# A change to a kernel

A Trainium2 kernel in raw Bass. Each change is traced through the code before it is run; then its result is given, and at the end why.

## The inputs

From the reference program:

~~~python
D_MODEL = 2048
BATCH = 1
SEQ = 256
DEPTH = 1
D_MIX = D_MODEL
D_SSD = D_MIX // 2
SSD_HEAD_DIM = 64
SSD_HEADS = D_SSD // SSD_HEAD_DIM
SSD_GROUPS = 2
SSD_HEADS_PER_GROUP = SSD_HEADS // SSD_GROUPS
SSD_STATE = 128
SSD_CONV = 5
SSD_CHUNK = 128
SSD_CONV_DIM = D_SSD + 2 * SSD_GROUPS * SSD_STATE
D_POOL = D_MIX - D_SSD
POOL_WINDOWS = (2, 4, 8, 16)
POOL_GROUPS = len(POOL_WINDOWS)
POOL_GROUP_DIM = D_POOL // POOL_GROUPS
D_IN_PROJ = D_SSD + SSD_CONV_DIM + 2 * SSD_HEADS + D_POOL
D_FF = 5632
FFN_CONV = 3
D_PLE = 256
EPS = 1e-6
F32 = jnp.float32
DEPTH_2 = 2
N_MIXERS = 2
N_FOX_LAYERS = (DEPTH_2 + 1) // 2
N_RET_LAYERS = DEPTH_2 // 2
FOX_HEAD_DIM = 128
FOX_HEADS = D_MODEL // FOX_HEAD_DIM
FOX_WIDTH = FOX_HEADS * FOX_HEAD_DIM
FOX_BLOCK = 128
FOX_IN_COLS = 4 * FOX_WIDTH + FOX_HEADS
RET_QK_DIM = 256
RET_HEADS = D_MODEL // RET_QK_DIM
RET_V_DIM = 2 * RET_QK_DIM
RET_QK_WIDTH = RET_HEADS * RET_QK_DIM
RET_V_WIDTH = RET_HEADS * RET_V_DIM
RET_CHUNK = 128
def setup_inputs(seed=0):
    out = dict(first_inputs(seed))
    for name, value in second_inputs(seed + 1).items():
        if name != "x":
            out[name + "_2"] = value
    return out
def setup_inputs(seed=0):
    import zlib
    import numpy as np
    out = dict(_drawn_inputs(seed))
    spreads = {}
    factors = {'mix_norm_pre': 2.675,
     'mix_norm_post': 3.727,
     'ssd_conv_b': 3.243,
     'ssd_norm': 5.015,
     'ffn_norm_pre': 3.505,
     'ffn_norm_post': 4.981,
     'ffn_conv_b': 5.13,
     'ple_norm_pre': 8.0,
     'ple_norm_post': 5.334,
     'fox_q_gain_2': 8.0,
     'fox_k_gain_2': 8.0,
     'ssd_d': 4.978}
    for name, (base, spread) in spreads.items():
        noise = np.random.default_rng([zlib.crc32(name.encode()), seed]).standard_normal(out[name].shape)
        drawn = base * np.exp(spread * noise) if base else spread * noise
        out[name] = __import__('jax').numpy.asarray(drawn.astype(out[name].dtype))
    for name, factor in factors.items():
        out[name] = (out[name] * factor).astype(out[name].dtype)
    return out
~~~

## The kernel

This version passes the check below. Parts that the changes do not touch are left out, as marked.

~~~python
import itertools
from collections import namedtuple
from contextlib import ExitStack
import numpy as np
import concourse.bass as bass
from concourse import mybir
F32 = mybir.dt.float32
FR = mybir.dt.float32r
ALU = mybir.AluOpType
ACT = mybir.ActivationFunctionType
AX = mybir.AxisListType.X
T = 256
D = 2048
KT = D // 128
# ... lines 15 to 23 left out
STARTS = [(0, 1), (1, 1), (2, 1), (3, 1), (4, 4), (8, 4), (12, 4)]
# ... lines 25 to 36 left out
for _name, _n in (("ident", 128), ("ones", 128), ("tri_up", 256), ("tri_lo", 256),
# ... lines 38 to 41 left out
def shape_constants():
# ... lines 43 to 51 left out
    parts = {"ident": np.eye(128, dtype=np.float32), "ones": one, "tri_up": np.hstack([up, one]),
# ... lines 53 to 57 left out
    for g, k in enumerate((2, 4, 8, 16)):
# ... lines 59 to 66 left out
Block = namedtuple("Block", "kind arg operand form cols tile tiles")
Use = namedtuple("Use", "mat col k0 n cols block first last part", defaults=("",))
SUMS = ("pair_sums", "full_sums")
COMBINED = (0, 1, 2, 3)
EARLY = ((0, 1, 2, 3), (0, 1))
def plan(combined, lead, between):
    turns = [(j, p) for j in range(2) for p in range(11) if p not in combined]
    groups, at = [], lead
    for p, n in zip(combined, between):
        groups.append((p, *turns[at:at + n]))
        at += n
    return turns[:lead], groups, turns[at:]
PLANS = ((plan((0, 1, 2, 3), 2, (2, 2, 2, 2)), plan((0, 1, 2, 3), 2, (2, 2, 2, 2))), (plan((0, 1), 6, (2, 2)), plan((0, 1), 4, (2, 2))))
IN_PAIRS = (0, 1)
MIXES = ()
def layout():
    uses, placed, count = [], [], {"tile": 0, "step": 0}
    def begin(kind, arg, operand, form="turned", cols=256):
        n = 2 if cols >= 256 else 1
        b = Block(kind, arg, operand, form, cols, count["tile"], n)
        count["tile"] += n
        return b
    def place(u, phase, step):
        placed.append((u, phase, u, count["step"], step))
        count["step"] += 1
    def late(u, *step):
        place(u, 0, step)
    def use(b, mat, col, k0, n, first=True, last=True):
        uses.append(Use(mat, col, k0, n, b.cols, b, first, last))
        if last:
            place(len(uses) - 1, 1, (b.kind, b))
        return len(uses) - 1
    def block(kind, arg, operand, mat, col, ks, form="turned", cols=256):
        b = begin(kind, arg, operand, form, cols)
        for k0, n in ks:
            u = use(b, mat, col, k0, n, (k0, n) == ks[0], (k0, n) == ks[-1])
        return u
    def side_by_side(*blocks, form="turned", cols=256):
        pair = [begin(kind, arg, operand, form, cols) for kind, arg, operand, _, _ in blocks]
        full = [(k, 1024 // cols) for k in range(0, 16, 1024 // cols)]
        for k in full:
# ... lines 108 to 113 stand in the diff
                placed[i] = (u, 2, v0, seq, step)
    def natural_out(kind, operand, mat, ks, last, ahead=None, lag=LAG, lead=2):
        first, rest = ks[:len(ks) - last], ks[len(ks) - last:]
        pair = []
        for c in range(2):
            b = begin(kind, c, operand, "natural", 512)
            pair.append(b)
            for k in first:
                u = use(b, mat, 512 * c, *k, first=k == ks[0], last=False)
        flush(u)
        for c in range(2):
            for k in rest:
                use(pair[c], mat, 512 * c, *k, first=False, last=k == ks[-1])
        block(kind, 2, operand, mat, 1024, ks, "natural", 512)
        if ahead is None:
            return block(kind, 3, operand, mat, 1536, ks, "natural", 512)
        return skewed(kind, 3, operand, mat, 1536, ks, ahead, lag, lead)
    def paired_out(kind, operand, mat, k, *plans, mixes=()):
        begun = len(uses) - 1
        for c, (start, groups, end) in zip((0, 2), plans):
            pair = [begin(kind, c + j, operand, "natural", 512) for j in range(2)]
            touched = set()
            def plain(j, p):
                first, last = j not in touched, j == 1 and (1, p) == end[-1]
                touched.add(j)
                use(pair[j], mat, 512 * (c + j), k + 2 * p, 2, first, last)
            def part(name, row, col, first, last=False):
                uses.append(Use(mat, 512 * (c + col), row, 1, 1024, pair[0], first, last, name))
                return len(uses) - 1
            for piece in start:
                plain(*piece)
            for p, *between in groups:
                first, last, row = p == groups[0][0], p == groups[-1][0], k + 2 * p
                a = part("upper", row, 0, first)
                late(max(a - 7, begun + 2) if k else a - 7, "sums", a)
                part("lower", row + 1, 0, first)
                for piece in between[:1]:
                    plain(*piece)
                part("pair_sums", row, 0, first)
                d = part("full_sums", row, 0, first, last)
                for piece in between[1:]:
# ... lines 155 to 167 left out
    def pairs(*k0):
        return [(k, 2) for k in k0]
    def skewed(kind, arg, operand, mat, col, ks, after, lag=LAG, lead=2):
        b = begin(kind, arg, operand, "skew", 512)
        n = len(ks)
        behind = 0
        for i, k in enumerate(ks):
            u = use(b, mat, col, *k, first=i == 0, last=i == n - 1)
# ... lines 176 to 178 left out
                behind += 1
            for i_, half in todo:
                late(u, "skew", b, u - i + i_, half)
                for step in after.get((i_, half), ()):
                    late(u, *step)
        return u
    full = [(k, 4) for k in range(0, 16, 4)]
    nat = [(k, 2) for k in range(0, 16, 2)]
    place(-1, 0, ("start",))
    for i in range(4):
        late(i, "load_natural", i)
        late(i + 4, "x_squares", i)
    late(7, "x_factor")
    late(13, "hot")
    late(11, "x_row")
    late(10, "x_row_out")
    late(4, "load_par")
    late(6, "load_con")
    late(14, "load_counts")
    xa0 = ("xa", 0)
    for c, col in ((8, 2048), (10, 2304), (0, 1024), (2, 1280), (4, 1536), (6, 1792)):
        e = block("conv", c, xa0, "w_in", col, STARTS if c == 8 else full)
        d, cuts = {8: 5, 10: 3}.get(c, 1), (0, 3, 5)
        late(e + d, "conv_scale", c)
        for i, (lo, hi) in enumerate(zip(cuts, cuts[1:])):
            late(e + d + 1 + i, "conv_taps", c, lo, hi)
        late(e + d + len(cuts), "conv_silu", c)
        if c == 10:
            late(e + 8, "make_cb")
            late(e + 9, "mask_cb")
        if c == 0:
            e = block("dt", 0, xa0, "w_in", 2560, [(0, 16)], "stacked", cols=32)
            late(e + 3, "dt_turn")
            late(e + 6, "cums")
            for h in range(16):
                t = e + (7 if h else 8) + 19 * (h // 2) // 4 + 2 * (h % 2)
                late(t, "decay", h)
                late(t + 1, "decay_args", h)
                late(t + 2, "decay_exp", h)
                late(t + 3, "head_w", h)
                late(t + 5, "head_out", h)
# ... lines 220 to 233 stand in the diff
        if c in (2, 6):
            n = e + (3 if c == 6 else 6)
# ... lines 236 to 244 stand in the diff
                              {(6, 1): [("rms_turn", 0, 0)], (7, 1): [("rms_turn", 0, 1)]})
    late(n + 4, "load_post", 0)
    late(n + 11, "load_x_again")
    m = ends["mix"]
    place(m, 4, ("rms", 0))
    place(m, 4, ("gate_pads",))
    for i in range(4, 8):
        place(m + i - 3, 4, ("rms_quad", 0, i))
    place(m + 8, 4, ("h_column", 0))
    place(m + 9, 4, ("h_row",))
    n = len(uses)
    late(n + 9, "load_p")
    late(n + 19, "split_p")
    for half in range(2):
        for q in range(11):
            f = 22 * half + 2 * q
            v = None
            if f == 0:
                e, v = side_by_side(("gate", 0, ("xa", 1), "w_ffn_up", 0), ("val", 0, ("xa", 1), "w_ffn_up", FF))
            else:
                e = block("gate", f, ("xa", 1), "w_ffn_up", 128 * f, full)
            d = {0: 8, 2: 4}.get(f, 2)
            late(e + d, "gate_scale", f)
            late(e + d + 1, "gate_taps", f)
            late(e + d + 2, "gate_gelu", f)
            e = v or block("val", f, ("xa", 1), "w_ffn_up", FF + 128 * f, full)
            d = {0: 9, 2: 3}.get(f, 1)
            late(e + d, "val_scale", f)
            late(e + d + 1, "val_gate", f)
            late(e + d + 2, "val_high", f)
            late(e + d + 3, "val_low", f)
            if half in IN_PAIRS and q in EARLY[half]:
                mix(e + d + 5, half, q)
        ends["up", half] = len(uses) - 1
        if half in IN_PAIRS:
            ends["down", half] = paired_out(f"down{half}", ("ff",), "w_ffn_down", 22 * half, *PLANS[half], mixes=MIXES if half else ())
        else:
            ends["down", half] = natural_out(f"down{half}", ("ff",), "w_ffn_down", pairs(*range(22 * half, 22 * half + 22, 2)), 3)
    d = ends["down", 1]
    late(d - 50, "load_post", 1)
    place(d, 4, ("rms", 1))
    for c in range(4):
        u = block("ple", c, ("p",), "w_ple", 512 * c, [(0, 2)], "natural", 512)
    ends["ple"] = u
    late(u + 4, "load_post", 2)
    for i, n in enumerate((2, 2, 3, 4, 5, 6, 7, 8)):
# ... lines 291 to 293 left out
    block("pgate", 2, ("xa", 2), "w_ple_gate", 1024, nat, "natural", 512)
# ... lines 295 to 299 left out
    for g in range(4):
        def gates(i):
            e = block("fgate", (g, i), xa3, "fox_w_in", 3 * D + 512 * g + 128 * i, full)
            late(e + 1, "fgate_silu", g, i)
        def values():
# ... lines 305 to 311 left out
            block("fv", g, xa3, "fox_w_in", 2 * D + 512 * g, nat, "natural", 512)
        def normed(w, col):
            e = block(w, g, xa3, "fox_w_in", col + 512 * g, nat, "natural", 512)
# ... lines 315 to 317 left out
        def heads(e, attend):
            for i, (n, late_by) in enumerate(zip((4, 5, 7, 8), attend)):
# ... lines 320 to 324 left out
        if g < 3:
            values()
            if g == 0:
                late(len(uses) + 30, "load_rows", 0)
                e = block("forget", 0, xa3, "fox_w_in", 4 * D, [(0, 16)], "stacked", cols=16)
# ... lines 330 to 344 left out
    for half in range(2):
        for h in range(4 * half, 4 * half + 4):
# ... lines 347 to 354 left out
            else:
                block("rv", h, xa4, "ret_w_in", 2 * D + 512 * h, nat, "natural", 512)
            e = block("rq", h, xa4, "ret_w_in", 256 * h, full)
            late(e + 1, "rq_turn", h)
            e = block("rk", h, xa4, "ret_w_in", D + 256 * h, full)
            late(e + 1, "rk_turn", h)
            for n, step in enumerate(("ret_scores", "ret_values", "ret_stats", "ret_norm")):
                late(e + 2 + n, step, h)
            e = block("rgate", h, xa4, "ret_w_in", 4 * D + 512 * h, nat, "natural", 512)
# ... lines 364 to 385 left out
    def of(self, *name):
        return self.sem, self.known[name] if self.known else 1
# ... lines 388 to 393 left out
        self.engine, self.passed = engine, {}
    def wait_ge(self, sem, n):
        if n > self.passed.get(sem.name, 0):
            self.engine.wait_ge(sem, n)
            self.passed[sem.name] = n
# ... lines 399 to 404 left out
def pieces_in_order(x):
    mats = {"w_in": x["w_in"][0], "w_out": x["w_out"][0], "w_ffn_up": x["w_ffn_up"][0],
# ... lines 407 to 412 left out
    for i, s in enumerate(layout()[0]):
        if s.part in SUMS:
            continue
        k = slice(128 * s.k0, 128 * (s.k0 + s.n))
# ... lines 417 to 421 left out
def block_kernel(nc, a, out):
# ... lines 423 to 427 left out
    with ExitStack() as ctx:
# ... lines 429 to 433 left out
        hT = sb("hT", [128, KT, T])
        with nc.sbuf_tensor("wide", [128, 2 * KT * T], F32) as wide:
            pass
        xa = sb("xa", [128, KT, 2 * T], FR)
# ... lines 438 to 443 left out
        S1 = sb("S1", [128, 16, T])
# ... lines 445 to 460 left out
        rows = sb("rows", [128, 2 * T], FR)
        bank = [ctx.enter_context(nc.psum_tensor(f"bank{i}", [128, 512], F32)) for i in range(8)]
# ... lines 463 to 469 left out
        par_in, con_in, counts_in, x_again, p_in, post_in, rows_in, stored = (
            semaphore(n) for n in ("par", "con", "counts", "x_again", "p", "post", "rows", "stored"))
# ... lines 472 to 478 left out
        def cc(name):
            return con[:, CCOL[name]:CCOL[name] + (128 if name in ("ident", "ones") else 256)]
# ... lines 481 to 484 left out
        ident, ones, up, lo = cc("ident"), cc("ones"), cc("tri_up"), cc("tri_lo")
# ... lines 486 to 495 left out
        xnat = flat(S2[:, 0:8, :]).rearrange("p (s c) -> p s c", s=2)
        cbm = [flat(S1[:, 12:15, :]), flat(S1[:, 8:11, :])]
# ... lines 498 to 515 left out
        q_t = [S1[:, i, :] for i in range(4)]
        k_t = [S1[:, 4 + i, :] for i in range(4)]
        g_t = [S1[:, 8 + i, :] for i in range(4)]
        v_t = flat(S1[:, 12:16, :]).rearrange("p (s c) -> p s c", s=2)
# ... lines 520 to 524 left out
        qk_t = {"fq": flat(S1[:, 0:4, :]), "fk": flat(S1[:, 4:8, :])}
# ... lines 526 to 543 left out
        sn = flat(S1[:, :, :]).rearrange("p (s c) -> p s c", s=2)
# ... lines 545 to 570 left out
        def operand(op, k):
            if op[0] == "xa":
                return xa[:, k, :]
            return xt({"xb": k, "pin": 16 + 2 * (op[-1] % 2) + k if op[0] == "pin" else 0, "p": 22 + k, "ff": k % 22,
                          "fox": k, "ret": k % 16}[op[0]])
        tile_of = {(s.block.kind, s.block.arg): s.block.tile for s in uses}
        start_of = {s.block: u for u, s in reversed(list(enumerate(uses)))}
        by_act = {b.tile + j for b in {s.block for s in uses} if b.kind in ("ple", "pgate", "fv", "rv", "rgate") + (() if 0 in IN_PAIRS else ("down0",)) for j in range(b.tiles)}
        LAST_SUMS = max([i for i, s in enumerate(uses) if s.part in SUMS and s.block.kind == "down0"], default=-1)
        loaded = [i for i, s in enumerate(uses) if s.part not in SUMS]
        turn_of = {i: n for n, i in enumerate(loaded)}
# ... lines 582 to 594 left out
        def sum_piece(i):
            return sums[uses[i].block.kind, uses[i].block.arg][SUMS.index(uses[i].part)]
# ... lines 597 to 608 left out
        def pieces(i):
# ... lines 610 to 613 left out
            if s.block.form == "stacked":
# ... lines 615 to 619 left out
        def x_tile(j):
            i = [i for i, (k0, n) in enumerate(STARTS) if k0 <= j < k0 + n][0]
            if i >= JOINED:
                return hT[:, j, :]
            k0, n = STARTS[i]
            return raw[i][:, T * (n + j - k0):T * (n + j - k0 + 1)]
# ... lines 626 to 628 left out
        def sync_program(sp, q):
# ... lines 630 to 648 left out
            for u in range(-1, N):
                if u >= 0:
                    load(u + 8)
                for step, *k in at[u]:
                    if step == "start":
                        sp.dma_start(par[:, 0:KT], a["par"][:, 0:KT]).then_inc(pre_in, 16)
                        for i, (k0, n) in enumerate(STARTS):
                            load(i)
                            if i >= JOINED:
                                sp.dma_start(hT[:, k0:k0 + n, :], x_view[:, k0:k0 + n, :]).then_inc(x_in[i], 16)
# ... lines 659 to 661 left out
                    elif step == "load_par":
                        sp.dma_start(con[:, 0:256], a["con"][:, 0:256]).then_inc(con_in, 16)
                        sp.dma_start(par[:, KT:], a["par"][:, KT:]).then_inc(par_in, 16)
                    elif step == "load_con":
                        sp.dma_start(con[:, 256:], a["con"][:, 256:]).then_inc(tables_in, 16)
                    elif step == "load_counts":
                        q.wait_ge(*x_low.of("xa", 0, KT - 1))
# ... lines 669 to 714 left out
        def tensor_program(pe, q):
# ... lines 716 to 718 left out
            def piece(u):
                s = uses[u]
                b = s.block
# ... lines 722 to 740 left out
                for k in range(s.n):
                    x = operand(b.operand, s.k0 + k)
                    q.wait_ge(*x_low.of(*b.operand, s.k0 + k))
                    for j in range(b.tiles):
                        n = b.tile + j
                        B = bank[n % 4]
                        start, stop = s.first and k == 0, s.last and k == s.n - 1
# ... lines 748 to 766 left out
                        if k == s.n - 1 and s.last:
# ... lines 768 to 770 left out
                    for j in range(b.tiles if b.form == "turned" else 0):
                        n, c = b.tile + j, slice(128 * j, min(128 * j + 128, s.cols))
                        m = mm(bank[n % 4][0:c.stop - c.start, 0:T], lo_[:, k, c], x[:, 0:T], False, s.last and k == s.n - 1)
                        if k == s.n - 1 and s.last:
# ... lines 775 to 777 left out
            def combined(u):
                s = uses[u]
                b, n, x = s.block, s.block.tile, s.k0 // 2 % 11
# ... lines 781 to 790 left out
                def mixture(v):
                    q.wait_ge(*x_low.of("mixed", s.k0 // 2))
# ... lines 793 to 800 left out
                def side_free(i):
                    if s.first:
# ... lines 803 to 808 left out
                    return s.first
                q.wait_ge(*w_low.of(u))
                if s.part == "upper":
                    m = product(bank[5], tokens(s.k0, 0), 0, side_free(5), s.last)
                elif s.part == "lower":
                    product(bank[n % 4], tokens(s.k0, 0), 0, begins(0))
                    m = product(bank[(n + 2) % 4], mixture(4), 1, begins(2))
                elif s.part == "pair_sums":
                    product(bank[6], mixture(1), 0, side_free(6), s.last)
                    m = product(bank[4], mixture(3), 1, side_free(4), s.last)
                else:
                    product(bank[7], mixture(2), 0, side_free(7), s.last)
                    m = product(bank[(n + 1) % 4], tokens(s.k0 + 1, 1), 1, begins(1), s.last)
                m.then_inc(*piece_tile.both(*([("tile", n), ("tile", n + 1)] if s.last else []), ("used", u)))
            def halved(u, t):
                s = uses[u]
                b = s.block
                _, hi, lo_ = [w.rearrange("p (k c) -> p k c", c=s.cols) for w in pieces(u)]
                for k in range(s.n):
                    x = operand(b.operand, s.k0 + k).rearrange("p (a t) -> p a t", a=2)[:, :, 128 * t:128 * t + 128]
                    q.wait_ge(*x_low.of(*b.operand, s.k0 + k, t))
                    for j in range(2):
                        B = bank[(b.tile + j) % 4]
                        start = s.first and k == 0 and t == 0
# ... lines 833 to 840 left out
            def rms_turn(r, i):
# ... lines 842 to 853 left out
                for n in range(4):
                    m = pe.transpose(B[:, 128 * n:128 * n + 128], h[:, t, 512 * c + 128 * n:512 * c + 128 * n + 128], ident)
                m.then_inc(*side("rms_turn", r, i))
            def half_piece(u, j):
                s = uses[u]
                b = s.block
# ... lines 860 to 862 left out
                if s.first:
                    q.wait_ge(*emptied(b.tile + j - 4))
                for k in range(s.n):
                    x = operand(b.operand, s.k0 + k)
                    q.wait_ge(*x_low.of(*b.operand, s.k0 + k, *([j] if b.kind in ("rv", "fv") else [])))
                    xh, xl = x[:, 128 * j:128 * j + 128], x[:, T + 128 * j:T + 128 * j + 128]
                    mm(B[:, :], xh, hi[:, k, :], s.first and k == 0)
                    mm(B[:, :], xl, hi[:, k, :], False)
                    m = mm(B[:, :], xh, lo_[:, k, :], False, s.last and k == s.n - 1)
                done = ([("tile", b.tile + j)] if s.last else []) + ([("used", u)] if j else [])
                if done:
                    m.then_inc(*piece_tile.both(*done))
            def turn_quad(i):
# ... lines 876 to 883 left out
                for n in range(4):
                    m = pe.transpose(B[:, 128 * n:128 * n + 128],
                                     hn[:, t, 512 * c + 128 * n:512 * c + 128 * n + 128], ident)
# ... lines 887 to 890 left out
            for u in range(-1, N):
# ... lines 892 to 896 left out
                if u == HALVED[-1]:
                    for i, v in enumerate(HALVED):
                        halved(v, 1)
                        rms_turn(0, 4 + i)
                for step, *k in at[u]:
# ... lines 902 to 907 left out
                    elif step == "layer_norm" and k[0]:
                        q.wait_ge(rows_in, 32)
                        for c in range(4):
                            q.wait_ge(*(x_low.of("ret", 31), act_evac.of("ret_norm", 7, 0), act_evac.of("ret_norm", 7, 1),
                                        x_low.of("ret", 29))[c])
                            mm(bank[4 + c][:, :], ident, rowb[:, 512 * c:512 * c + 512], True)
# ... lines 914 to 921 left out
                    elif step == "h_row":
                        q.wait_ge(*vec_val.of("h_column", 0))
                        q.wait_ge(*x_low.of("quad", 0, 4))
                        for t in range(2):
                            m = mm(bank[4][:, 128 * t:128 * t + 128], rsn[:, t:t + 1].broadcast_to((128, 128)), ident,
                                   t == 0, t == 1)
                        m.then_inc(*side("h_row"))
                    elif step == "x_row":
                        q.wait_ge(*vec_val.of("rsn"))
                        q.wait_ge(con_in, 16)
                        for t in range(2):
                            m = mm(bank[4][:, 128 * t:128 * t + 128], rsn[:, t:t + 1].broadcast_to((128, 128)), ident,
                                   t == 0, t == 1)
                        m.then_inc(*side("x_row"))
                    elif step == "dt_turn":
                        q.wait_ge(*vec_evac.of("tile", tile_of["dt", 0]))
                        q.wait_ge(con_in, 16)
                        for t in range(2):
                            m = pe.transpose(bank[7][:, 64 * t:64 * t + 64], ev[0:64, 4, 128 * t:128 * t + 128],
                                             ident[0:64, 0:64])
                        m.then_inc(*side("dt_turn"))
                    elif step == "cums":
                        d0f, d0b, d1f, d1b = da[:, 0:16], da[:, 16:32], da[:, 32:48], da[:, 48:64]
                        q.wait_ge(*vec_val.of("da"))
                        q.wait_ge(tables_in, 16)
                        mm(bank[6][:, 0:16], up[:, 0:128], d0f, True)
                        mm(bank[6][:, 16:32], lo[:, 128:256], d0b, False)
                        mm(bank[6][:, 16:32], ones, d1b, False)
                        mm(bank[6][:, 32:48], ones, d0f, False)
                        mm(bank[6][:, 32:48], up[:, 0:128], d1f, False)
                        mm(bank[6][:, 48:64], lo[:, 128:256], d1b, False, True).then_inc(*side("sums"))
                        mm(bank[7][0:16, 0:256], d0f, up[:, 0:256], True)
                        mm(bank[7][0:16, 128:256], d1f, up[:, 0:128], False)
                        mm(bank[7][0:16, 256:512], d1b, lo[:, 0:256], False)
                        mm(bank[7][0:16, 256:384], d0b, lo[:, 128:256], False, True).then_inc(*side("rows"))
                    elif step == "make_cb":
                        q.wait_ge(*act_evac.of("x_row"))
                        for g in range(2):
                            q.wait_ge(*act_val.of("conv", 8 + g))
                            q.wait_ge(*act_val.of("conv", 10 + g))
                            for s in range(2):
                                m = mm(bank[4 + g][:, 256 * s:256 * s + 256], S1[:, 8 + g, 128 * s:128 * s + 128],
                                       S1[:, 10 + g, :], True, True)
# ... lines 965 to 974 stand in the diff
                        B = bank[4 + h % 2]
                        q.wait_ge(*(act_evac.of("args", h - 2) if h >= 2 else vec_val.of("cb", h, 5)))
                        q.wait_ge(*vec_val.of("rows"))
                        q.wait_ge(*act_val.of("hot"))
                        mm(B[:, :], hot[:, h:h + 1].broadcast_to((128, 128)), rows[:, :], True,
                           True).then_inc(*side("decay", h))
                    elif step == "head_out":
                        h, = k
                        if h % 2 == 0:
                            continue
                        c = h // 2
                        q.wait_ge(*(vec_val.of("y", c - 1) if c else vec_val.of("sums")))
                        q.wait_ge(*act_evac.of("xnat", c))
                        q.wait_ge(*vec_val.of("w", h - 1, 5))
                        q.wait_ge(*vec_val.of("w", h, 5))
                        for t in range(2):
                            for i in range(2):
                                mm(bank[6][64 * i:64 * i + 64, 0:256], xnat[:, t, 64 * (h - 1 + i):64 * (h + i)],
                                   W[i][:, 256 * t:256 * t + 256], t == 0)
                            for i in range(2):
                                m = mm(bank[6][64 * i:64 * i + 64, 128 * t:128 * t + 128],
                                       xnat[:, t, 64 * (h - 1 + i):64 * (h + i)], wt[2 * i + t], False, t == 1)
                        m.then_inc(*side.both(("y", h - 1), ("y", h)))
                    elif step == "z_norm":
                        g, = k
                        q.wait_ge(*(act_evac.of("z_norm", 0) if g else act_evac.of("xnat", 7)))
                        q.wait_ge(*pool_val.of("z_sum", 5 if g else 3))
                        m = mm(bank[7][:, 0:T], ones, acc[:, :], True, not g)
                        for i in (6, 7) if g else ():
                            q.wait_ge(*squares.of("z", i))
                            m = mm(bank[7][:, 0:T], ones, sq[:, i % 2, :], False, i == 7)
                        m.then_inc(*side("z_norm", g))
                    elif step == "forget_turn":
                        q.wait_ge(*vec_evac.of("tile", tile_of["forget", 0]))
                        q.wait_ge(*x_low.of("quad", 2, 7))
                        for t in range(2):
                            m = pe.transpose(bank[7][:, 32 * t:32 * t + 32], ev[0:32, 4, 128 * t:128 * t + 128],
                                             ident[0:32, 0:32])
                        m.then_inc(*side("forget_turn"))
                    elif step == "forget_sums":
                        q.wait_ge(*vec_val.of("forget"))
# ... lines 1016 to 1021 left out
                    elif step in ("fq_turn", "fk_turn"):
# ... lines 1023 to 1033 left out
                        for i in range(4):
                            for t in range(2):
                                o = 256 * (i % 2) + 128 * t
                                m = pe.transpose(bank[6 + i // 2][:, o:o + 128], qkn[w][:, t, 128 * i:128 * i + 128], ident)
                            if i % 2:
                                m.then_inc(*side(w + "_turn", g, i // 2))
                    elif step == "scores":
# ... lines 1041 to 1051 left out
                        mm(B[:, 0:384], hot[:, h:h + 1].broadcast_to((128, 128)), rows[:, 0:384], False,
                           True).then_inc(*side("scores", h))
                    elif step == "turn_p":
# ... lines 1055 to 1057 left out
                        for n in range(3):
                            m = pe.transpose(bank[7][:, 128 * n:128 * n + 128], P[h % 2][:, 128 * n:128 * n + 128], ident)
# ... lines 1060 to 1090 left out
                    elif step == "ret_turn":
# ... lines 1092 to 1094 left out
                        for i in range(2):
# ... lines 1096 to 1099 left out
                            for j in range(2):
                                c = slice(128 * (2 * i + j), 128 * (2 * i + j) + 128)
                                for t in range(2):
                                    o = 256 * j + 128 * t
                                    m = pe.transpose(bank[4 if i else 7][:, o:o + 128], ro[:, t, c], ident)
                            m.then_inc(*side("ret_turn", h, i))
        def scalar_program(act, q):
# ... lines 1107 to 1192 left out
            for u in range(-1, N):
                if 0 <= u < N - AHEAD and u not in HELD_BACK:
                    split(u + AHEAD)
                for step, *k in at[u]:
                    if step == "start":
# ... lines 1198 to 1200 left out
                        for i, (k0, n) in enumerate(STARTS):
# ... lines 1202 to 1204 left out
                            for j in range(k0, k0 + n):
                                act.activation(xa[:, j, 0:T], x_tile(j), ACT.Copy,
                                               scale=pc("mix_pre", j)).then_inc(*x_high("xa", 0, j))
                    elif step == "hot":
                        q.wait_ge(con_in, 16)
                        act.activation(rows[:, 0:T], con[:, 0:T], ACT.Copy, scale=0.0)
                        act.activation(rows[:, T:2 * T], con[:, 0:T], ACT.Copy, scale=0.0).then_inc(*act_val("no_rows"))
                        act.activation(hot[0:32, :], ident[0:32, 0:16], ACT.Copy)
                        act.activation(hot[32:64, :], ident[32:64, 32:48], ACT.Copy)
                        act.activation(hot[64:128, :], ident[64:128, 0:16], ACT.Copy).then_inc(*act_val("hot"))
# ... lines 1215 to 1217 left out
                        t = i // 2
                        for c in (2 * (i % 2), 2 * (i % 2) + 1):
                            square_sum(sn[:, t, 512 * c:512 * c + 512], ss[:, t, c:c + 1], "x", t, c)
                    elif step == "x_factor":
                        q.wait_ge(*vec_val.of("x_sum"))
                        act.activation(rsn[:, :], rsn[:, :], ACT.Sqrt, scale=1.0 / D, bias=eps6).then_inc(*act_val("x_root"))
                    elif step == "x_row_out":
                        q.wait_ge(*side.of("x_row"))
                        act.activation(rs[:, :], bank[4][:, 0:T], ACT.Copy).then_inc(*act_evac("x_row"))
                    elif step == "h_column":
                        r, = k
                        q.wait_ge(*vec_val.of("h_sum", r))
                        act.activation(rsn[:, :], rsn[:, :], ACT.Sqrt, scale=1.0 / D, bias=eps6).then_inc(*act_val("h_column", r))
                    elif step == "h_row":
                        q.wait_ge(*vec_val.of("z_scale", 7))
                        q.wait_ge(*side.of("h_row"))
                        act.activation(rs[:, :], bank[4][:, 0:T], ACT.Copy).then_inc(*act_evac("h_row"))
                    elif step == "conv_taps" and k[1] == 0:
                        c, _, _ = k
                        q.wait_ge(par_in, 16)
                        for j in range(2):
                            m = CONV.index(c)
                            if m >= 2:
                                q.wait_ge(*act_val.of("conv", CONV[m - 2] + j))
                            q.wait_ge(*pool_val.of("conv_scale", c + j))
                            act.activation(conv_y(c, j), conv_pad(c, j)[:, 0:T], ACT.Identity, scale=pc("conv_w", 5 * (c + j)),
                                           bias=pc("conv_b", c + j)).then_inc(*act_val("tap", c, j))
                    elif step == "conv_silu":
                        c, = k
                        for j in range(2):
                            q.wait_ge(*vec_val.of("tap", c, j, 4))
                            act.activation(S1[:, c + j, :], conv_y(c, j), ACT.Silu).then_inc(*act_val("conv", c + j))
                    elif step == "dt_turn":
                        logs_of("dt", dtv, 64)
                    elif step == "cums":
                        q.wait_ge(*side.of("rows"))
                        act.activation(rowf, bank[7][0:16, :], ACT.Copy).then_inc(*act_evac("rows"))
                        q.wait_ge(*act_evac.now())
                        q.wait_ge(*act_val.of("no_rows"))
                        act.activation(rows[0:16, :], rowf, ACT.Copy).then_inc(*act_val("rows"))
                    elif step == "xnat":
# ... lines 1259 to 1265 stand in the diff
                        q.wait_ge(*side.of("decay", h))
                        q.wait_ge(*vec_val.of("sums"))
                        if h >= 2:
                            q.wait_ge(*vec_val.of("w", h - 2, 3))
                        for first, last, src, n in ((0, 256, 0, h), (256, 384, 128, 32 + h), (384, 512, 256, 16 + h),
                                                    (512, 768, 256, 48 + h)):
                            m = act.activation(E[h % 2][:, first:last], bank[4 + h % 2][:, src:src + last - first],
                                               ACT.Relu, scale=-1.0, bias=A[:, n:n + 1])
                        m.then_inc(*act_evac("args", h))
                    elif step == "decay_exp":
                        h, = k
                        q.wait_ge(*act_evac.of("args", h))
                        act.activation(E[h % 2], E[h % 2], ACT.Exp, scale=-1.0).then_inc(*act_val("E", h))
                    elif step == "pool_split":
                        g, = k
                        for j in range(2):
                            q.wait_ge(*pool_val.of("pool", g, j, "y"))
                            if g >= 2:
                                q.wait_ge(*piece_tile.of("tile", tile_of["pool_out", g - 2] + 1))
                            act.activation(xt(16 + 2 * (g % 2) + j)[:, 0:T], pool_y(g, j),
                                           ACT.Copy).then_inc(*x_high("pin", g, j))
                    elif step == "pool_out_split":
                        g, = k
                        for j in range(2):
                            q.wait_ge(*vec_evac.of("tile", tile_of["pool_out", g] + j))
                            act.activation(xb[:, 8 + 2 * g + j, 0:T], ev[:, 4 + j, :], ACT.Copy,
                                           scale=pc("pool_scale", 2 * g + j)).then_inc(*x_high("xb", 8 + 2 * g + j))
                    elif step == "z_silu":
                        c, = k
                        for j in range(2):
                            q.wait_ge(*(vec_val if c == 6 else pool_val).of("z_scale", c + j))
                            act.activation(z_y(c, j), z_y(c, j), ACT.Silu).then_inc(*act_val("z", c + j))
                    elif step == "z_square":
                        c, = k
                        for i in (c, c + 1):
                            q.wait_ge(*pool_val.of("z_gate", i))
                            if i >= 2:
                                q.wait_ge(*pool_val.of("z_sum", i - 2))
                            act.activation(sq[:, i % 2, :], S1[:, i, :], ACT.Square).then_inc(*squares("z", i))
                    elif step == "z_norm":
                        g, = k
# ... lines 1307 to 1311 left out
                    elif step == "z_split":
                        for i in (k[0], k[0] + 1):
                            q.wait_ge(*vec_val.of("z_normed", i))
                            act.activation(xb[:, i, 0:T], S1[:, i, :], ACT.Copy).then_inc(*x_high("xb", i))
# ... lines 1316 to 1334 left out
                    elif step == "fold":
# ... lines 1336 to 1344 left out
                        act.activation(folded(kind, c, 0, 0), bank[5][:, :], ACT.Copy).then_inc(*act_evac("first", kind, c))
# ... lines 1346 to 1452 left out
                    elif step == "forget_sums":
                        q.wait_ge(*vec_val.of("forget_row"))
                        act.activation(rows[0:16, 0:128], rowf[:, 0:128], ACT.Copy)
                        act.activation(rows[0:16, 128:384], rowf[:, 0:T], ACT.Copy).then_inc(*act_val("forget_rows"))
# ... lines 1457 to 1572 left out
        def vector_program(dve, q):
# ... lines 1574 to 1679 left out
            def rms_low(r, i):
# ... lines 1681 to 1683 left out
                def names(js, last):
                    return ([("quad", r, i)] if last else []) + [("xa", r + 1, j, t) for j in js] + (
# ... lines 1686 to 1713 left out
            def z_add(b):
                c = b.arg
                for j in range(2):
                    n = b.tile + j
                    q.wait_ge(*(pool_val.of("z_gate", c - 4 + j) if c >= 4 else x_low.of("pin", 2 + c // 2, j)))
# ... lines 1719 to 1724 left out
            for u in range(-1, N):
# ... lines 1726 to 1732 left out
                for step, *k in at[u]:
                    if step == "start":
# ... lines 1735 to 1738 left out
                        for i, (k0, n) in enumerate(STARTS):
                            split(i)
                            for j in range(k0, k0 + n):
# ... lines 1742 to 1757 left out
                    elif step == "conv_taps":
                        c, first, last = k
                        for i in range(max(first, 1), last):
# ... lines 1761 to 1786 left out
                    elif step == "cums":
                        q.wait_ge(*side.of("sums"))
                        dve.tensor_copy(A, bank[6][:, 0:64]).then_inc(*vec_val("sums"))
                        q.wait_ge(*act_val.of("rows"))
                        tt(rows[32:48, :], rowf, f32(rows[0:16, :]), ALU.subtract).then_inc(*vec_val("rows"))
                    elif step == "mask_cb":
                        q.wait_ge(*side.of("cb"))
                        q.wait_ge(tables_in, 16)
                        for g in range(2):
                            for n, (src, mask) in enumerate(((0, up[:, 0:128]), (128, None), (384, up[:, 0:128]),
# ... lines 1797 to 1817 left out
                    elif step == "head_out":
                        h, = k
                        if h % 2:
                            c = h // 2
                            q.wait_ge(*side.of("y", h))
                            stt(S1[:, c, :], S1[:, c, :], pc("ssd_d", c), bank[6][:, 0:T], ALU.mult,
# ... lines 1824 to 1831 left out
                    elif step == "pool_split":
                        g, = k
                        for j in range(2):
                            x = xt(16 + 2 * (g % 2) + j)
                            q.wait_ge(*x_high.of("pin", g, j))
                            tt(x[:, T:2 * T], pool_y(g, j), f32(x[:, 0:T]), ALU.subtract).then_inc(*x_low("pin", g, j))
                    elif step == "pool_out":
# ... lines 1839 to 1847 left out
                    elif step == "pool_out_split":
# ... lines 1849 to 1860 left out
                    elif step == "z_split":
                        first, = k
                        q.wait_ge(*vec_val.of("z_root", first // 4))
                        for i in (first, first + 1):
                            stt(S1[:, i, :], S1[:, i, :], pc("ssd_norm", i), rs2[:, :], ALU.mult,
                                ALU.mult).then_inc(*vec_val("z_normed", i))
                        for i in (first, first + 1):
                            q.wait_ge(*x_high.of("xb", i))
                            tt(xb[:, i, T:2 * T], S1[:, i, :], f32(xb[:, i, 0:T]), ALU.subtract).then_inc(*x_low("xb", i))
# ... lines 1870 to 1981 left out
                    elif step == "fold":
                        kind, c, d = k
                        x = [[folded(kind, c, t, j) for j in range(2)] for t in range(2)]
                        q.wait_ge(*act_evac.of("first", kind, c))
# ... lines 1986 to 2044 left out
                    elif step == "forget_sums":
# ... lines 2046 to 2050 left out
                        tt(rows[32:48, 0:128], rowf[:, 0:128], f32(rows[0:16, 0:128]), ALU.subtract)
                        tt(rows[32:48, 128:384], rowf[:, 0:T], f32(rows[0:16, 128:384]),
# ... lines 2053 to 2119 left out
                    elif step == "layer_norm":
# ... lines 2121 to 2151 left out
                        else:
# ... lines 2153 to 2163 left out
                            ts(diagonal, ident, ln_b[:, 1:2], None, ALU.mult).then_inc(*vec_val("diagonal"))
# ... lines 2165 to 2246 left out
        def pool_program(pool, q):
            def tt(o, x, y, op):
                return pool.tensor_tensor(o, x, y, op)
            def add_to_sum(x, first):
                if first:
# ... lines 2252 to 2254 left out
            for u in range(-1, N):
                for step, *k in at[u]:
# ... lines 2257 to 2265 left out
                    elif step == "pool":
# ... lines 2267 to 2269 left out
                        for j in range(2):
# ... lines 2271 to 2283 left out
                            q.wait_ge(*(x_low.of("pin", g - 2, j) if g >= 2 else act_val.of("conv", 4 + 2 * g + j)))
# ... lines 2285 to 2293 left out
                    elif step == "z_gate":
                        c, = k
                        for j in range(2):
                            q.wait_ge(*vec_val.of("y", c + j))
                            q.wait_ge(*act_val.of("z", c + j))
                            tt(S1[:, c + j, :], S1[:, c + j, :], z_y(c, j), ALU.mult).then_inc(*pool_val("z_gate", c + j))
# ... lines 2300 to 2346 left out
                    elif step == "sums":
                        a, = k
                        pair, full = sums[uses[a].block.kind, uses[a].block.arg]
                        earlier = [i for i, s in enumerate(uses[:a]) if s.part == "full_sums"]
                        if earlier:
                            q.wait_ge(*w_low.of(earlier[-1]))
                        if uses[a].first:
                            q.wait_ge(*(x_low.of("ff", 21 if uses[a].block.arg else 0) if uses[a].block.kind == "down0"
# ... lines 2355 to 2361 left out
                        tt(full[:, 0:512], pair[:, 0:512], low[:, 512:1024], ALU.add).then_inc(*pool_val("sum", a, 3))
                        q.wait_ge(*pool_val.now())
                        tt(full[:, 512:1024], full[:, 0:512], low[:, 0:512], ALU.add).then_inc(*pool_val("sum", a, 4))
# ... lines 2365 to 2415 left out
def kernel(**inputs):
# ... lines 2417 to 2436 left out
    arrays = {
        "x": _np.ascontiguousarray(x["x"][0]),
        "post": _np.ascontiguousarray(_np.vstack([x["mix_norm_post"], x["ffn_norm_post"], x["ple_norm_post"]])),
        "xT": _np.ascontiguousarray(x["x"][0].T.reshape(KT, 128, T).transpose(1, 0, 2).reshape(128, KT * T)), "pT": _np.ascontiguousarray(x["p"][0, 0].T),
# ... lines 2441 to 2453 left out
~~~

## The check

Each version is built for the chip and then run in the instruction-level simulator with its race detector on. The run must end, and the outputs must be finite and agree with the reference within bounds. A version can fail by a data race, a semaphore race, a deadlock, NaN or inf, wrong values, a read of memory that it has not written, or a refusal by the build. The simulator fills memory that was never written with NaN and refuses most reads of bytes that still belong to an earlier tile.

## Change 1, to the kernel above

~~~diff
--- before.py
+++ after.py
@@ -108,6 +108,13 @@
             for b, (_, _, _, mat, col) in zip(pair, blocks):
                 u = use(b, mat, col, *k, first=k == full[0], last=k == full[-1])
         return [u - 1, u]
+    def around(outer, inner):
+        b, c = (begin(*o[:3]) for o in (outer, inner))
+        for i, (k0, n) in enumerate(full):
+            u = use(b, *outer[3:], k0, n, first=i == 0, last=k0 + n == KT)
+            if i == 0:
+                v = use(c, *inner[3:], 0, 2)
+        return u, v
     def flush(u):
         for i, (v, phase, v0, seq, step) in enumerate(placed):
             if v > u:
@@ -220,14 +227,23 @@
         if c < 8:
             for j in range(2):
                 late(e + (8 if c == 0 else 6) + j, "xnat", c + j)
+    def pool_out(g):
+        return "pool_out", g, ("pin", g), f"pool{g}", 0
     for g in range(4):
-        e = block("pool", g, xa0, "w_in", 2592 + 256 * g, full)
+        pool = "pool", g, xa0, "w_in", 2592 + 256 * g
+        if g == 3:
+            e, v = around(pool, pool_out(0))
+            late(v + 1, "pool_out_split", 0)
+        else:
+            e = block(*pool, full)
         late(e + 6, "pool_split", g)
-        if g > 1:
-            e = block("pool_out", g - 2, ("pin", g - 2), f"pool{g - 2}", 0, [(0, 2)])
-            late(e + 1, "pool_out_split", g - 2)
     for c in (0, 2, 4, 6):
-        e = block("z", c, xa0, "w_in", 128 * c, full)
+        z = "z", c, xa0, "w_in", 128 * c
+        if c < 6:
+            e, v = around(z, pool_out(1 + c // 2))
+            late(v + 1, "pool_out_split", 1 + c // 2)
+        else:
+            e = block(*z, full)
         late(e + 1, "z_silu", c)
         late(e + 2, "z_gate", c)
         late(e + (2 if c == 6 else 3), "z_square", c)
@@ -236,9 +252,6 @@
             late(n, "z_norm", c // 4)
             late(n + 1, "z_split", 4 * (c // 4))
             late(n + 2, "z_split", 4 * (c // 4) + 2)
-        if c < 4:
-            e = block("pool_out", 2 + c // 2, ("pin", 2 + c // 2), f"pool{2 + c // 2}", 0, [(0, 2)])
-            late(e + 1, "pool_out_split", 2 + c // 2)
     ends = {"in": len(uses) - 1}
     n = len(uses)
     ends["mix"] = natural_out("mix", ("xb",), "w_out", pairs(8, 10, 12, 14, 0, 2, 4, 6), 2,
@@ -965,10 +978,11 @@
                         m.then_inc(*side("cb"))
                     elif step == "xnat":
                         c, = k
-                        q.wait_ge(*(act_evac.of("xnat", c - 1) if c else act_evac.of("rows")))
+                        q.wait_ge(*(act_evac.of("xnat", c - 2) if c > 1 else act_evac.of("rows")))
                         q.wait_ge(*act_val.of("conv", c))
+                        o = 256 * (c % 2)
                         for s in range(2):
-                            m = pe.transpose(bank[7][:, 128 * s:128 * s + 128], S1[:, c, 128 * s:128 * s + 128], ident)
+                            m = pe.transpose(bank[7][:, o + 128 * s:o + 128 * s + 128], S1[:, c, 128 * s:128 * s + 128], ident)
                         m.then_inc(*side("xnat", c))
                     elif step == "decay":
                         h, = k
@@ -1259,7 +1273,7 @@
                         c, = k
                         q.wait_ge(*side.of("xnat", c))
                         act.activation(xnat[:, :, 128 * c:128 * c + 128],
-                                       bank[7][:, 0:256].rearrange("p (s t) -> p s t", s=2),
+                                       bank[7][:, 256 * (c % 2):256 * (c % 2) + 256].rearrange("p (s t) -> p s t", s=2),
                                        ACT.Copy).then_inc(*act_evac("xnat", c))
                     elif step == "decay_args":
                         h, = k
~~~

### Trace

1. The diff, hunk by hunk.
 - `around(outer, inner)` is new. It opens block b (two tiles), then block c (two tiles), and places the single use of c after the first use of b.
 - `pool_out(g)` becomes a tuple helper. pool_out 0 moves inside pool 3, and pool_out 1, 2, 3 move inside z 0, 2, 4. The old `block("pool_out", ...)` calls go.
 - Tensor `xnat` step: the wait moves from `xnat c-1` to `xnat c-2`, and the target is columns `o = 256 * (c % 2)` of `bank[7]`.
 - Scalar `xnat` step: it reads the same half of `bank[7]`.

2. Arguments of `around`. For pool 3 the outer tuple is ("pool", 3, xa0, "w_in", 3360). `begin(*o[:3])` takes kind, arg and operand, with form "turned" and cols 256, so two tiles each. `use(b, *outer[3:], k0, n, ...)` passes mat and col. `full` is [(0,4),(4,4),(8,4),(12,4)], and last is true only at 12+4 == 16. The inner use is (0,2) with first and last both defaulting to True, as the old `[(0, 2)]` had. The names are legal and u, v return the last outer use and the inner use.

3. Tiles and banks. Let pool 3 own tiles t, t+1. Then pool_out 0 owns t+2, t+3, z 0 owns t+4, t+5, and pool_out 1 owns t+6, t+7. Banks are `n % 4`, so the inner pair never shares a bank with the open outer pair, and the outer accumulation is not cleared by the inner start. pool_out 1 needs t+2, t+3 emptied, which is pool_out 0, drained one block before. z 0 needs t, t+1, drained at pool 3's last use. `side_by_side` already interleaves two open blocks in this manner. Is there a cycle? The inner evacuation is placed at use v and the outer one at use u > v. Both follow their products, so none appears in the printed waits.

4. Does each pool_out find its operand? Let pool 0 end at use p. Pools 1, 2 end at p+4, p+8. Pool 3 spans p+9, inner p+10, then p+11 to p+13. `pool_split` g comes at end+6: p+6, p+10, p+14, p+19. The pool_out uses are p+10, p+15, p+20, p+25 (z 0 spans p+14 to p+18, z 2 p+19 to p+23, z 4 starts at p+24). Each lies after its split, and the engine waits on `x_low.of("pin", ...)` anyway.

5. Reuse of `xt(16 + 2*(g%2) + j)`. `pool_split` 2 at p+14 waits for the tile of pool_out 0 (p+10). `pool_split` 3 at p+19 waits for pool_out 1 (p+15). Neither wait looks ahead. z 0's evacuation at p+18 waits for `x_low.of("pin", 2, j)`, produced at p+14. z 2's at p+23 waits for pin 3, produced at p+19. This closes the deadlock question for the moved blocks.

6. `pool_out_split` at v+1 reads `ev[:, 4 + j, :]` behind `vec_evac.of("tile", ...)`. pool_out evacuations stay about five uses apart. The guard on overwriting that part of `ev` is in left-out lines; the new order spreads pool_outs rather than crowding them. `e` still means the z block for z_silu, z_gate and n.

7. Now xnat. The tensor engine, c = 0: it waits for `act_evac.of("rows")` and `conv 0`, then writes bank 7 columns 0:256 and increments `side("xnat", 0)`. The scalar engine waits on that and copies columns 0:256, on all 128 partitions, into `xnat`. For c = 1 the tensor engine waits again for `act_evac.of("rows")` (since c > 1 is false) and for `conv 1`, then writes bank 7 columns 256:512, all 128 partitions. Bytes: 0 to 1023 against 1024 to 2047, both in the same 2 KiB bank.
 The bytes are disjoint, and c = 2 waits for `xnat 0` before reusing the low half, so values are not overwritten. The Trainium skill's PSUM page says, however, that a collision goes by bank and 32-partition quadrant, disjoint columns included: a TensorE write against a ScalarE read raises it and the reads come back wrong.

8. Does some other wait put the copy of xnat 0 before the transposes of xnat 1? In the c == 0 branch e is the dt use, so xnat 0 is at e+8 and xnat 1 at e+9. `conv_silu` 0, which gives conv 1, was placed off the earlier conv block, before dt, so `act_val.of("conv", 1)` is an earlier scalar instruction than the copy. The piece between them waits for `w_low.of(u)`, whose scalar split is issued AHEAD uses before, and for `emptied` tiles. `decay` 1, also at e+9, waits for `vec_val.of("cb", 1, 5)`, `rows` and `hot`, and `h >= 2` is needed before it waits on scalar `args`. `decay` 0 at e+8 is similar. None of these printed waits carries `act_evac("xnat", 0)`. Time spent in the intervening matmuls is no ordering.

9. Middle and last trips. xnat 3 waits for `xnat 1` while the copy of xnat 2 may be running, and xnat 7 waits for `xnat 5` while copy 6 may run. Some decay waits on `args` may order some of these pairs, but not the first. `z_norm` 0 waits for `xnat 7`, which by in-order scalar copies covers the tail. The surrounding code keeps bank granularity: `fq_turn` increments once per bank, and `ret_turn` puts i = 0 and i = 1 in banks 7 and 4. The removed wait was what kept one engine at a time in bank 7.

10. Weighing. The `around` reshuffle holds in the printed waits. The xnat change leaves a tensor write and a scalar read of bank 7, all quadrants, unordered from the pair c = 0, 1 onward. This comes before the moved pool_outs in the program. Forecast: the race detector reports a PSUM bank conflict between the transposes of xnat 1 and the scalar copy of xnat 0. The remaining doubt is whether the checker compares banks or only bytes.

Verdict before the run: it fails with a data race (chance of passing: 14 in 100).

### Result

The version failed with a data race.

~~~text
PsumBankConflict: PSUM bank conflict (core 0): Activation READ(bank7) and the earlier PE WRITE(bank7) both use PSUM bank 7, partitions 0-31, and nothing orders them: the earlier instruction is PE instruction #380 and engine Activation is only synchronized with PE instructions through #361.
Prior Instruction I-2211 :  PE Matmult out=[dt.float32@bank7_set+384:[[512, 128], [1, 128]]] in=[dt.float32@con_set:[[1536, 128], [1, 128]], dt.float32@S1_set+384:[[4096, 128], [1, 128]]] start_tensor_calc=True stop_tensor_calc=True is_transpose=True tile_size=(128, 128) tile_position=(0, 0)  update:S[s_side]++1
Current Instruction I-15049 : ACT Activation wait:S[s_side]>=7 out=[dt.float32@S2_set:[[4096, 128], [1024, 2], [1, 128]]] in=[dt.float32@bank7_set:[[512, 128], [1, 256]], 0, 1, 0] func=ActivationFunctionType.Copy  update:S[s_act_evac]++1
~~~

## Trying a fix

Steps 7 to 10 found it. PE #380, writing `bank7` from element 384, is the second transpose of `xnat` 1; I-15049 is the copy of `xnat` 0, synchronized with PE through #361. The repair must wait for copy `c - 1`; different halves share one bank.

~~~diff
--- before.py
+++ after.py
@@ -979,5 +979,5 @@
                     elif step == "xnat":
                         c, = k
-                        q.wait_ge(*(act_evac.of("xnat", c - 2) if c > 1 else act_evac.of("rows")))
+                        q.wait_ge(*(act_evac.of("xnat", c - 1) if c else act_evac.of("rows")))
                         q.wait_ge(*act_val.of("conv", c))
                         o = 256 * (c % 2)
~~~

Each pair of transposes now follows the preceding scalar copy, and each copy already waits for its own `side` increment, so the two engines alternate in bank 7 across all eight trips. The alternating halves and the `around` order remain. The wait existed before the change, so a new cycle is unlikely. The residual risk is a fault the first one hid: the moved pool_outs against left-out guards on `ev` or `pool_y`. Chance of passing: 88 in 100.

The patched version passed the check.

The run confirms that waiting for copy `c - 1` clears the `bank7` conflict and that the moved pool_outs pass with it; the patched version was not run on a chip. The patch cures the fault. It gives up the overlap of each transpose pair with the previous copy, so the alternating halves stay but no longer serve a purpose. The forecast's "left-out guards on `ev` or `pool_y`" was a doubt about unprinted lines.

## Why change 1 failed

The deciding rule, in the message and in the Trainium skill's PSUM page, is that two engines on one bank and 32-partition quadrant need an order, whatever the columns. Before the change, `act_evac.of("xnat", c - 1)` gave that order.

A chip would be harmed if the two overlap: the PSUM page measured TensorE writes against ScalarE reads at disjoint columns as `PSUM_COLLISION`, and colliding reads mostly return wrong data. The overlap itself was not run on a chip.

The trace in hindsight. The forecast was right. Step 7 decided it by applying the bank-and-quadrant rule to xnat 0 and xnat 1; step 8 then searched the printed waits for an order and found none.

Step 6 is false where it says that the new order spreads the pool_outs: with step 4's p they stood at p+9, p+14, p+19 and p+24 before, and stand at p+10, p+15, p+20 and p+25 after, five uses apart both times. Step 6 also rested on left-out lines for the guard of `ev`, and step 8 on an unprinted AHEAD. The result settles step 10's doubt: the checker compares banks. The patched version keeps the moved pool_outs, so the conclusion of steps 3 to 6, that the move is safe, stands in the simulator.

To carry over. When a PSUM buffer is split into column halves to loosen a wait between any two of TensorE, ScalarE and VectorE, check whether both accesses use one bank and a common 32-partition quadrant; if they do and no other wait orders them, the looser wait leaves a bank conflict even though no byte is shared.
